# A change to a kernel

A Trainium2 kernel in raw Bass. Each change is traced through the code before it is run; then its result is given, and at the end why.

## The inputs

From the reference program:

~~~python
D_MODEL = 1024
BATCH = 1
SEQ = 512
DEPTH = 2
DEC_BATCH = 8
DEC_SEQ = 1
PAST_LEN = 4096
PAGE_SIZE = 128
N_AB = (DEPTH + 1) // 2
N_C = DEPTH // 2
EPS = 1e-6
D_A = D_MODEL // 2
CONV_W = 31
H_B = 4
D_BV = D_MODEL // 2
D_BK = D_BV // 2
DK_B = D_BK // H_B
DV_B = D_BV // H_B
GATE_RANK = 16
GATE_TAU = 16.0
GLA_CHUNK = 64
D_IN_AB = 2 * D_A + 2 * D_BK + 2 * D_BV + GATE_RANK
H_C = 16
D_NOPE = 64
D_ROPE = 32
D_V = 64
R_Q = 384
R_KV = 256
D_IN_C = R_Q + R_KV + D_ROPE
ROPE_BASE = 10000.0
MLA_SCALE = (D_NOPE + D_ROPE) ** -0.5
Q_BLOCK = 128
H_P = 8
N_KEYS = 128
N_EXPERTS = N_KEYS * N_KEYS
D_KEY = 256
D_HALF = D_KEY // 2
TOPK = 16
PEER_BLOCK = 128
kernel_name = 'hybrid_conv_gla_mla_peer_step'
~~~

The reference program's inputs, by name, type and shape:

~~~text
x_prompt: float32 [1, 512, 1024]
x_sample: float32 [8, 1, 1024]
cache_ckv: float32 [1, 320, 128, 256]
cache_kpe: float32 [1, 320, 128, 32]
state_conv: float32 [1, 8, 30, 512]
state_gla: float32 [1, 8, 4, 64, 128]
page_table: int32 [8, 32]
ab_norm: float32 [1, 1024]
ab_w_in: float32 [1, 1024, 2576]
conv_w: float32 [1, 31, 512]
conv_b: float32 [1, 512]
conv_ln_g: float32 [1, 512]
conv_ln_b: float32 [1, 512]
gla_w_gate: float32 [1, 16, 256]
gla_b_gate: float32 [1, 256]
gla_head_g: float32 [1, 128]
ab_w_out: float32 [1, 1024, 1024]
c_norm: float32 [1, 1024]
c_w_in: float32 [1, 1024, 672]
c_q_norm: float32 [1, 384]
c_kv_norm: float32 [1, 256]
c_w_q_b: float32 [1, 384, 1536]
c_w_uk: float32 [1, 256, 16, 64]
c_w_uv: float32 [1, 256, 16, 64]
c_w_out: float32 [1, 1024, 1024]
ffn_norm: float32 [2, 1024]
peer_w_q: float32 [2, 1024, 2048]
peer_keys: float32 [2, 8, 2, 128, 128]
peer_u: float32 [2, 16384, 1024]
peer_v: float32 [2, 16384, 1024]
final_norm: float32 [1024]
~~~

## The kernel

This version passes the check below. Parts that the changes do not touch are left out, as marked.

~~~python
from contextlib import ExitStack
import numpy as np
import concourse.bass as bass
from concourse import mybir
F32 = mybir.dt.float32
I32 = mybir.dt.int32
U32 = mybir.dt.uint32
ALU = mybir.AluOpType
ACT = mybir.ActivationFunctionType
AX = mybir.AxisListType
D_MODEL, SEQ, DEC_BATCH, PAST_LEN, PAGE = 1024, 512, 8, 4096, 128
EPS = 1e-6
D_A, CONV_W, H_B, D_BV, D_BK, DK_B, DV_B, GATE_RANK = 512, 31, 4, 512, 256, 64, 128, 16
GATE_TAU = 16.0
D_IN_AB = 2 * D_A + 2 * D_BK + 2 * D_BV + GATE_RANK
H_C, D_NOPE, D_ROPE, D_V, R_Q, R_KV = 16, 64, 32, 64, 384, 256
D_IN_C = R_Q + R_KV + D_ROPE
ROPE_BASE = 10000.0
MLA_SCALE = (D_NOPE + D_ROPE) ** -0.5
H_P, N_KEYS, D_KEY, D_HALF, TOPK = 8, 128, 256, 128, 16
# ... lines 21 to 23 left out
NT = SEQ // 128
# ... lines 25 to 39 left out
    def sem(name):
        made.append(nc.alloc_semaphore(prefix + name))
        return made[-1]
# ... lines 43 to 56 left out
def even_layer(nc, w, out, ident, x_sb):
    with ExitStack() as ctx:
        def sb(name, shape, dt=F32):
            return ctx.enter_context(nc.sbuf_tensor("a_" + name, shape, dt))
        sem = signals(nc, ctx, "a_")
# ... lines 62 to 90 left out
        own_seq = sb("own_seq", [DEC_BATCH, DEC_BATCH])
# ... lines 92 to 94 left out
        xs = scratch[:, 0:2 * D_MODEL].rearrange("p (b n) -> p b n", b=2)
# ... lines 96 to 124 left out
        def pair(t, rows=128):
            return t[0:rows, :].rearrange("p (b n) -> p b n", b=2)[:, :, 0:half]
        def halves(ap):
            return ap.rearrange("p (b n) -> p b n", b=2)
        def by_head(t, c, h):
            at = 512 * (h % 2) + 256 * (c % 2) + 128 * (h // 2)
            return ps[t][:, at:at + 128]
# ... lines 132 to 161 left out
        def _(sp):
            for (lo, hi), arrived in zip(W_IN_COLS, w_in_in):
                for k in range(KC):
                    sp.dma_start(w_in[:, k, lo:hi], w["ab_w_in"][0, 128 * k:128 * k + 128, lo:hi]).then_inc(arrived, 16)
            sp.dma_start(masks[:], w["level_masks"]).then_inc(masks_in, 16)
            sp.wait_ge(row_ps, NT + 1)
            sp.dma_start(w_out, w["ab_w_out"][0].rearrange("(k p) n -> p k n", p=128)).then_inc(w_out_in, 16)
# ... lines 169 to 171 left out
            sp.dma_start(out["new_conv_sample"][0, :, 0:PAD - 1, :], w["state_conv"][0, :, 1:PAD, :]).then_inc(stores, 16)
# ... lines 173 to 200 left out
        def _(act):
            act.dma_start(norm_col[:], w["ab_norm_cols"]).then_inc(small_in, 16)
            act.dma_start(conv_wc[:], w["conv_w_cols"]).then_inc(small_in, 16)
            act.dma_start(chan[:], w["chan_cols"]).then_inc(small_in, 16)
            act.dma_start(w_gate[:], w["gla_w_gate"][0]).then_inc(small_in, 16)
            act.dma_start(gate_b[:], w["gate_b_cols"]).then_inc(small_in, 16)
            act.dma_start(head_gain[:], w["gla_head_g"].to_broadcast([128, DV_B])).then_inc(small_in, 16)
            act.dma_start(own_seq[:], w["own_seq"]).then_inc(small_in, 16)
            act.dma_start(st_conv[:], w["state_conv_cols"]).then_inc(state_in, 16)
# ... lines 210 to 212 left out
            def channel_out(j):
# ... lines 214 to 219 left out
                elif j in (K0, K1):
                    ins = nc.scalar.copy(halves(kT[:, j - K0, :]), pair(src))
                elif j in (Q0, Q1):
# ... lines 223 to 264 left out
            for g in range(2):
                act.dma_start(s_smp[:, g], w["state_gla"][0, :, 2 * g:2 * g + 2].rearrange("b h k v -> (h k) b v")).then_inc(state_in, 16)
# ... lines 267 to 297 left out
        def _(dve):
# ... lines 299 to 304 left out
            for t in range(NT + 1):
                n = rows_of(t)
                nc.vector.tensor_tensor_reduce(u[0:n, 2 * (t % 2):2 * (t % 2) + 2, PAD:PAD + 512], x_sb[0:n, t, :].rearrange("p (a b) -> p a b", a=2),
                                               x_sb[0:n, t, :].rearrange("p (a b) -> p a b", a=2), 1.0 / D_MODEL, 0.0,
# ... lines 309 to 414 left out
            for c in range(NT):
# ... lines 416 to 418 left out
                for g in range(2):
                    for h in range(2):
                        rows = slice(64 * h, 64 * h + 64)
                        src = kv_bank(c)[rows, 256 * g + 128 * h:256 * g + 128 * h + 128]
                        if c == 0:
                            last = nc.vector.tensor_copy(state[rows, 1, g, :], src)
                        else:
                            last = nc.vector.scalar_tensor_tensor(out=state[rows, c + 1, g, :], in0=state[rows, c, g, :], scalar=bend[rows, g, c:c + 1],
# ... lines 427 to 447 left out
            def v_block(h):
                if h >= 2:
                    dve.wait_ge(skv_ps, h - 1)
                nc.vector.tensor_tensor(vblk[:, h % 2], bc(v[0:DEC_BATCH, NT, DV_B * h:DV_B * h + DV_B].unsqueeze(1), [DEC_BATCH, DEC_BATCH, DV_B]),
                                        bc(own_seq[:].unsqueeze(2), [DEC_BATCH, DEC_BATCH, DV_B]), ALU.mult).then_inc(vblk_ready, 1)
            v_block(0)
            v_block(1)
            for h in range(H_B):
                rows = slice(64 * (h % 2), 64 * (h % 2) + 64)
                dve.wait_ge(skv_ps, h + 1)
                dve.wait_ge(s_decayed, 2)
                nc.vector.tensor_tensor(s_smp[rows, h // 2], s_smp[rows, h // 2], ps[0][rows, :].rearrange("p (b v) -> p b v", b=DEC_BATCH), ALU.add).then_inc(skv_used, 1)
                if h + 2 < H_B:
                    v_block(h + 2)
            for h in range(H_B):
                dve.wait_ge(so_ps, h + 1)
                step(nc.vector.tensor_tensor(vblk[:, 0], ps[3][0:DEC_BATCH, :].rearrange("p (b v) -> p b v", b=DEC_BATCH),
                                             bc(own_seq[:].unsqueeze(2), [DEC_BATCH, DEC_BATCH, DV_B]), ALU.mult))
# ... lines 466 to 473 left out
        def _(pe):
            for t in range(NT + 1):
# ... lines 476 to 479 left out
                for k in range(KC):
                    last = nc.tensor.transpose(ps[2 + t % 2][:, 128 * k:128 * k + n], xs[0:n, t % 2, 128 * k:128 * k + 128], ident[0:n, 0:n])
                last.then_inc(xT_ps, 1)
            pe.wait_ge(xT_ready, NT + 1)
            def channel_job(j):
# ... lines 485 to 489 left out
                rows = GATE_RANK if j == GLOW else 128
                if j in (L0, L1):
                    pe.wait_ge(job_act, evacuated(GLOW)[1])
                for b in range(2):
                    dst = ps[j % 2][0:rows, 512 * b:512 * b + half]
# ... lines 495 to 497 left out
                    for k in range(KC):
                        last = nc.tensor.matmul(dst, w_in[:, k, JOB_COLS[j]:JOB_COLS[j] + rows], xT[:, k, half * b:half * b + half],
# ... lines 500 to 535 left out
            def last_rows():
                pe.wait_ge(xc_ready, 1)
                for c in range(4):
                    nc.tensor.transpose(ps[2][0:PAD, 128 * c:128 * c + 128], u[:, c, SEQ:SEQ + PAD], ident[:])
                    last = nc.tensor.transpose(ps[2][0:DEC_BATCH, 512 + 128 * c:512 + 128 * c + 128], u[:, c, PAD + SEQ:PAD + TOK], ident[:])
                last.then_inc(tail_ps, 1)
            for l in range(LEVELS + 1):
# ... lines 543 to 548 left out
                for cp in range(2):
# ... lines 550 to 552 left out
                    for c in (2 * cp, 2 * cp + 1):
                        for h in range(H_B):
                            rows = slice(64 * (h % 2), 64 * (h % 2) + 64)
                            last = nc.tensor.matmul(by_head(i % 2, c, h), k_[rows, h // 2, 128 * c:128 * c + 128],
                                                    q_[rows, h // 2, 128 * c:128 * c + 128], start=True, stop=True)
# ... lines 558 to 565 left out
            for c in range(NT):
                for g in range(2):
                    last = nc.tensor.transpose(ps[2][:, 256 * c + 128 * g:256 * c + 128 * g + 128], kD[:, g, 128 * c:128 * c + 128], ident[:])
            last.then_inc(kdt_ps, 1)
            pe.wait_ge(kdt_ready, 1)
            for g in range(2):
                last = nc.tensor.transpose(ps[2][0:DEC_BATCH, 128 * g:128 * g + 128], kT[:, g, SEQ:TOK], ident[:])
# ... lines 573 to 578 left out
            def b_transposed(t):
# ... lines 580 to 585 left out
                for c in range(4):
                    last = nc.tensor.transpose(ps[2][:, n * c:n * c + n], b_rows[0:n, t % 2, 128 * c:128 * c + 128], ident[0:n, 0:n])
                last.then_inc(bT_ps, 1)
            for t in range(NT):
# ... lines 590 to 593 left out
                for h in range(H_B):
                    rows = slice(64 * (h % 2), 64 * (h % 2) + 64)
                    dst = by_head(1 + 2 * (t % 2), 0, h)
                    last = nc.tensor.matmul(dst, attn[:, t // 2, h % 2, t % 2, 128 * (h // 2):128 * (h // 2) + 128], v[:, t, 128 * h:128 * h + 128], start=True, stop=(t == 0))
                    if t:
                        last = nc.tensor.matmul(dst, qB[rows, h // 2, 128 * t:128 * t + 128], state[rows, t, h // 2, :], start=False, stop=True)
# ... lines 600 to 605 left out
            for h in range(H_B):
                rows = slice(64 * (h % 2), 64 * (h % 2) + 64)
# ... lines 608 to 610 left out
                for b in range(2):
                    last = nc.tensor.matmul(ps[0][rows, 512 * b:512 * b + 512], k_rows[:, 64 * h:64 * h + 64],
# ... lines 613 to 615 left out
            for h in range(H_B):
                rows = slice(64 * (h % 2), 64 * (h % 2) + 64)
                if h:
                    pe.wait_ge(so_used, h)
                for b in range(2):
                    last = nc.tensor.matmul(ps[3][0:DEC_BATCH, 512 * b:512 * b + 512], qT[rows, h // 2, SEQ:TOK],
                                            s_smp[rows, h // 2, 4 * b:4 * b + 4, :].rearrange("p b v -> p (b v)"), start=True, stop=True)
# ... lines 623 to 636 left out
RING = 8
GROUP = 2
GROUPS = TOPK // GROUP
NEG = -3.0e38
def peer_layer(nc, w, layer, ident, x_sb):
    with ExitStack() as ctx:
        def sb(name, shape, dt=F32):
            return ctx.enter_context(nc.sbuf_tensor(f"p{layer}_{name}", shape, dt))
        def psum(name, shape):
            return ctx.enter_context(nc.psum_tensor(f"p{layer}_{name}", shape, F32))
        sem = signals(nc, ctx, f"p{layer}_")
        rows = sb("rows", [128, RING, 2 * D_MODEL])
        w_q = sb("w_q", [128, KC, H_P * D_KEY])
        keysT = sb("keysT", [128, 2 * H_P * N_KEYS])
        gain = sb("gain", [128, D_MODEL])
        zero = sb("zero", [128, 128])
        eps = sb("eps", [128, 1])
        iota16 = sb("iota16", [128, TOPK])
        spread = sb("spread", [DEC_BATCH, 128])
        gatherT = sb("gatherT", [128, DEC_BATCH])
        own_k = sb("own_k", [128, TOPK])
        x_cur = sb("x_cur", [128, D_MODEL])
        x_next = sb("x_next", [128, D_MODEL])
        xT = sb("xT", [128, KC, 128])
        xT_first = sb("xT_first", [128, KC, 128])
        sq = sb("sq", [128, D_MODEL])
# ... lines 663 to 687 left out
        ids_lo = sb("ids_lo", [128, TOPK // 2], U32)
        ids_hi = sb("ids_hi", [128, TOPK // 2], U32)
        gate = sb("gate", [128, TOPK])
        dots = sb("dots", [128, 4, GROUP])
        acts = sb("acts", [128, 4, GROUP])
        diag = sb("diag", [128, 4, GROUP, 128])
        acc = psum("acc", [128, D_MODEL])
        turn = psum("turn", [128, D_MODEL])
        q_bank = psum("q_bank", [128, 512])
        s_bank = psum("s_bank", [128, 512])
        loaded, w_q_first, w_q_in, zeroed = sem("loaded"), sem("w_q_first"), sem("w_q_in"), sem("zeroed")
        sq_ready, root_ready, xn_ready, xT_ps, xT_ready, xcur_ready = (sem("sq_ready"), sem("root_ready"), sem("xn_ready"), sem("xT_ps"), sem("xT_ready"), sem("xcur_ready"))
        q_ps, q_ready, s_ps, s_ready, routed, rel_ready, ex_ready = (sem("q_ps"), sem("q_ready"), sem("s_ps"), sem("s_ready"), sem("routed"), sem("rel_ready"), sem("ex_ready"))
        qT_ps, qT_ready, looked = sem("qT_ps"), sem("qT_ready"), sem("looked")
        rt, inv_ready, gates_ready, gate_copied = sem("rt"), sem("inv_ready"), sem("gates_ready"), sem("gate_copied")
# ... lines 703 to 708 stand in the diff
        R_STEPS = 18
        block = ctx.enter_context(nc.Block())
        @block.sync
        def _(sp):
            sp.dma_start(gain[:], w["ffn_norm"][layer:layer + 1, :].to_broadcast([128, D_MODEL])).then_inc(loaded, 16)
            sp.dma_start(iota16[:], w["iota16"]).then_inc(loaded, 16)
            sp.dma_start(spread[:], w["spread"]).then_inc(loaded, 16)
            sp.dma_start(gatherT[:], w["gatherT"]).then_inc(loaded, 16)
            sp.dma_start(own_k[:], w["own_k"]).then_inc(loaded, 16)
            sp.dma_start(keysT[:], w["keysT"][layer]).then_inc(loaded, 16)
            for heads, arrived in (((0, 1), w_q_first), ((1, H_P), w_q_in)):
                cols = slice(D_KEY * heads[0], D_KEY * heads[1])
                for k in range(KC):
                    sp.dma_start(w_q[:, k, cols], w["peer_w_q"][layer, 128 * k:128 * k + 128, cols]).then_inc(arrived, 16)
        @block.gpsimd
# ... lines 724 to 754 stand in the diff
                n = rows_of(t) if isinstance(t, int) else 128
                if not first:
                    act.wait_ge(xn_ready, t)
                    act.sem_inc(paced_act, 1)
                nc.scalar.activation(sq[0:n, :], x_sb[0:n, t, :] if isinstance(t, int) else x_sb[:, bass.ds(t, 1), :].rearrange("p a n -> p (a n)"),
                                     ACT.Square, scale=D_MODEL ** -0.5, accum_out=rstd[0:n, :]).then_inc(sq_ready, 1)
                act.wait_ge(sq_ready, t + 1)
                nc.scalar.activation(rstd[0:n, :], rstd[0:n, :], ACT.Sqrt, bias=eps[0:n, :]).then_inc(root_ready, 1)
# ... lines 763 to 778 left out
            def gelu(i, g):
                act.wait_ge(dotted, i + 1)
                nc.scalar.activation(acts[:, g % 4, :], dots[:, g % 4, :], ACT.Gelu).then_inc(gelud, 1)
            def first_window(h):
                a, b = 2 * h + 1, 2 * h + 2
                i = h * GROUPS
# ... lines 785 to 795 left out
                for g in range(5, GROUPS):
                    gelu(i + g, g)
                exps(b, 128)
            def window(t, h, n, opens=False):
                m = (t + 1) * H_P + h
                i = (t * H_P + h) * GROUPS
# ... lines 802 to 813 left out
                for g in range(3, GROUPS - 1):
                    gelu(i + g, g)
                exps(m, n)
                gelu(i + GROUPS - 1, GROUPS - 1)
# ... lines 818 to 836 left out
            for g in range(H_P // GROUP):
                gelu(NT * H_P * GROUPS + g, g)
        @block.vector
        def _(dve):
            def after(sem_, value):
                dve.wait_ge(sem_, value)
                dve.sem_inc(paced_dve, 1)
            def prepare(t, inverses, first=False):
                n = rows_of(t) if isinstance(t, int) else 128
# ... lines 846 to 850 left out
                nc.vector.scalar_tensor_tensor(out=x_next[0:n, :], in0=x_sb[0:n, t, :] if isinstance(t, int) else x_sb[:, bass.ds(t, 1), :].rearrange("p a n -> p (a n)"),
                                               scalar=rstd[0:n, :], in1=gain[0:n, :], op0=ALU.mult, op1=ALU.mult).then_inc(xn_ready, 1)
            def route(r, m, n, h, inverses):
# ... lines 854 to 889 left out
                def lookup():
# ... lines 891 to 896 left out
                    nc.vector.tensor_tensor(hit[0:n].rearrange("p c k j -> p (c k) j"), bc(splitf[0:n].rearrange("p c k -> p (c k)").unsqueeze(2), [n, 2 * TOPK, TOPK]),
                                            bc(iota16[0:n, :].unsqueeze(1), [n, 2 * TOPK, TOPK]), ALU.is_equal).then_inc(looked, 1)
# ... lines 899 to 903 left out
                    if n == 128:
                        dst = ids[:, bass.ds(m * TOPK, TOPK)] if not isinstance(m, int) else ids[:, m * TOPK:m * TOPK + TOPK]
                    else:
                        dst = smp[0:n, 0, bass.ds(h * TOPK, TOPK)]
                    nc.vector.scalar_tensor_tensor(out=dst, in0=sel[0:n, 0, :], scalar=float(N_KEYS), in1=sel[0:n, 1, :], op0=ALU.mult, op1=ALU.add).then_inc(routed, 1)
                def softmax():
# ... lines 910 to 912 left out
                    if n == 128:
                        dst = gates[:, bass.ds(m * TOPK, TOPK)] if not isinstance(m, int) else gates[:, m * TOPK:m * TOPK + TOPK]
                    else:
                        dst = smp[0:n, 1, bass.ds(h * TOPK, TOPK)]
                    nc.vector.tensor_scalar(dst, ex[0:n, :], ex_inv[0:n, :], None, ALU.mult).then_inc(gates_ready, 1)
                return [first8, next8, pairs, lookup], softmax
            def dot(n, g, table=TOPK // RING):
                for j in range(GROUP):
                    k = g * GROUP + j
                    dve.wait_ge(rows_in[k % RING], (n * table + k // RING + 1) * 16)
                    last = nc.vector.tensor_tensor_reduce(rows[:, k % RING, 0:D_MODEL], rows[:, k % RING, 0:D_MODEL], x_cur[:], 1.0, 0.0,
                                                          ALU.mult, ALU.add, dots[:, g % 4, j:j + 1])
                last.then_inc(dotted, 1)
            def weigh(i, g, wide=True):
                dve.wait_ge(gelud, i + 1)
                for j in range(GROUP):
                    k = g * GROUP + j
                    dst, unit = (diag[:, g % 4, j, :], ident[:]) if wide else (diag[:, g % 4, j, 0:DEC_BATCH], gatherT[:])
# ... lines 931 to 936 stand in the diff
                nc.vector.tensor_copy(dst[:], src).then_inc(sem_, 1)
            def take_gate(n, made):
                dve.wait_ge(gates_ready, made)
                after(diag_ready, n * GROUPS + 1)
                src = gates[:, n * TOPK:n * TOPK + TOPK] if isinstance(n, int) else gates[:, bass.ds(n * TOPK, TOPK)]
                nc.vector.tensor_copy(gate[:], src).then_inc(gate_copied, 1)
                dve.wait_ge(gate_copied, n + 1)
            def first_window(h):
# ... lines 945 to 948 left out
                for g in range(GROUPS):
                    dot(h, g)
                    if g == 0:
                        copy_ids(ids_hi, h, 8, hi_ready)
                    else:
                        weigh(h * GROUPS + g - 1, g - 1)
                    if 1 <= g < 5:
                        parts_a[g - 1]()
                    if g == 4:
                        dve.wait_ge(routed, b)
                        copy_ids(ids_lo, h + 1, 0, lo_ready)
# ... lines 960 to 963 left out
                weigh(h * GROUPS + GROUPS - 1, GROUPS - 1)
                softmax_b()
            def window(t, h, rows_next, last_head=False, made=None):
                n = t * H_P + h
                m = n + H_P
                parts, softmax = route(m, m, rows_next, h, (t + 1) * (H_P + 1) + h + 2)
                take_gate(n, n + 1 if made is None else made)
                for g in range(GROUPS):
# ... lines 972 to 978 stand in the diff
                        weigh(n * GROUPS + g - 1, g - 1)
                    if 3 <= g < 7:
                        parts[g - 3]()
                softmax()
                weigh(n * GROUPS + GROUPS - 1, GROUPS - 1)
            def next_x(t):
                dve.wait_ge(dotted, t * H_P * GROUPS)
                nc.vector.tensor_copy(x_cur[:], x_next[:]).then_inc(xcur_ready, 1)
                dve.wait_ge(xcur_ready, t + 1)
            def add_to_x(t):
                n = rows_of(t) if isinstance(t, int) else 128
                xt = x_sb[0:n, t, :] if isinstance(t, int) else x_sb[:, bass.ds(t, 1), :].rearrange("p a n -> p (a n)")
                dve.wait_ge(acc_ready, t + 1)
# ... lines 992 to 997 stand in the diff
            nc.vector.tensor_copy(x_cur[:], x_next[:]).then_inc(xcur_ready, 1)
            parts, softmax = route(0, 0, 128, 0, 2)
            for part in parts:
                part()
            dve.wait_ge(routed, 1)
            copy_ids(ids_lo, 0, 0, lo_ready)
            softmax()
            prepare(1, 3)
# ... lines 1006 to 1014 left out
                next_x(t + 1)
                add_to_x(t)
            prepare(NT, NT * (H_P + 1) + 1)
            with dve.Fori(0, H_P - 1) as h:
                window(NT - 1, h, DEC_BATCH)
            window(NT - 1, H_P - 1, DEC_BATCH, last_head=True)
            dve.wait_ge(spread_ps, 1)
            nc.vector.tensor_tensor(smp_hit[:], q_bank[:, 0:256].rearrange("p (a k) -> p a k", k=TOPK), bc(own_k[:].unsqueeze(1), [128, 2 * H_P, TOPK]), ALU.mult).then_inc(smp_step, 1)
# ... lines 1023 to 1028 stand in the diff
            dve.wait_ge(dotted, NT * H_P * GROUPS)
            nc.vector.tensor_copy(x_cur[:], turn[:, :]).then_inc(xcur_ready, 1)
            add_to_x(NT - 1)
            dve.wait_ge(xcur_ready, NT + 1)
            dve.wait_ge(gate_copied, NT * H_P + 1)
            for g in range(H_P // GROUP):
                dot(NT * H_P, g)
                if g:
                    weigh(NT * H_P * GROUPS + g - 1, g - 1, wide=False)
            weigh(NT * H_P * GROUPS + 3, 3, wide=False)
            add_to_x(NT)
        @block.tensor
        def _(pe):
            def transpose_x(t):
                n = rows_of(t) if isinstance(t, int) else 128
                pe.wait_ge(xn_ready, t + 1)
                for k in range(KC):
                    last = nc.tensor.transpose(turn[:, 128 * k:128 * k + n], x_next[0:n, 128 * k:128 * k + 128], ident[0:n, 0:n])
                last.then_inc(xT_ps, 1)
                pe.wait_ge(xT_ready, t + 1)
            def queries(m, h, n, first=False, src=xT):
                if not first:
                    pe.wait_ge(qT_ready, m)
                for k in range(KC):
                    cols = w_q[:, k, bass.ds(h * D_KEY, D_KEY)]
                    last = nc.tensor.matmul(q_bank[0:n, 0:D_KEY], src[:, k, 0:n], cols, start=(k == 0), stop=(k == KC - 1))
                last.then_inc(q_ps, 1)
            def transpose_q(m, n):
                pe.wait_ge(q_ready, m + 1)
                pe.sem_inc(paced_pe, 1)
                for c in range(2):
                    last = nc.tensor.transpose(q_bank[:, 256 + 128 * c:256 + 128 * c + n], q_rows[0:n, 128 * c:128 * c + 128], ident[0:n, 0:n])
                last.then_inc(qT_ps, 1)
            def scores(m, h, n, first=False):
# ... lines 1063 to 1065 left out
                for c in range(2):
                    last = nc.tensor.matmul(s_bank[0:n, 128 * c:128 * c + 128], qT[:, c, 0:n], keysT[:, bass.ds((2 * h + c) * N_KEYS, N_KEYS)], start=True, stop=True)
                last.then_inc(s_ps, 1)
            def open_acc(t, n):
                pe.wait_ge(acc_used, t + 1)
                for b in range(2):
                    nc.tensor.matmul(acc[0:n, 512 * b:512 * b + 512], zero[:, 0:n], keysT[:, 0:512], start=True, stop=False)
            def close_acc(n):
                for b in range(2):
                    last = nc.tensor.matmul(acc[0:n, 512 * b:512 * b + 512], zero[:, 0:n], keysT[:, 0:512], start=False, stop=True)
                last.then_inc(acc_ready, 1)
            def experts(i, g, n):
# ... lines 1078 to 1083 stand in the diff
                    last.then_inc(rows_used, 1)
            def first_window(h):
                a, b = 2 * h + 1, 2 * h + 2
                i = h * GROUPS
                queries(a, h + 1, 128, src=xT_first)
                transpose_q(a, 128)
                scores(a, h + 1, 128)
                experts(i, 0, 128)
# ... lines 1092 to 1097 left out
                for g in range(4, GROUPS):
                    experts(i + g, g, 128)
            def spread_sample():
                pe.wait_ge(gates_ready, (NT + 1) * H_P)
                pe.wait_ge(routed, (NT + 1) * H_P)
                nc.tensor.matmul(q_bank[:, 0:256], spread[:], smp[:].rearrange("p c n -> p (c n)"), start=True, stop=True)
                for b in range(2):
                    last = nc.tensor.matmul(turn[:, 512 * b:512 * b + 512], spread[:], x_next[0:DEC_BATCH, 512 * b:512 * b + 512], start=True, stop=True)
                last.then_inc(spread_ps, 1)
            def window(t, h, n, opens=False, before_last=None):
                m = (t + 1) * H_P + h
                i = (t * H_P + h) * GROUPS
# ... lines 1110 to 1119 left out
                for g in range(2, GROUPS):
                    if g == GROUPS - 1 and before_last:
# ... lines 1122 to 1152 left out
            for g in range(H_P // GROUP):
                experts(NT * H_P * GROUPS + g, g, DEC_BATCH)
            close_acc(DEC_BATCH)
def latent_projections(nc, w, out, ident, x_sb, smp):
    with ExitStack() as ctx:
        def sb(name, shape, dt=F32):
            return ctx.enter_context(nc.sbuf_tensor("c_" + name, shape, dt))
        sem = signals(nc, ctx, "c_")
# ... lines 1161 to 1164 left out
        w_out = sb("w_out", [128, KC, D_MODEL])
# ... lines 1166 to 1168 left out
        cos2 = sb("cos2", [128, NT + 1, D_ROPE])
        sin2 = sb("sin2", [128, NT + 1, D_ROPE])
        eps = sb("eps", [128, 1])
        causal = sb("causal", [128, 128])
        o = sb("o", [128, D_MODEL])
        rstd = sb("rstd", [128, 1])
        rstd2 = sb("rstd2", [128, 2])
        xs = sb("xs", [128, D_MODEL])
# ... lines 1177 to 1205 left out
        def _(sp):
            for dst, name in ((norm_col, "c_norm_cols"), (qn_col, "q_norm_cols"), (cos2, "cos2"), (sin2, "sin2"), (causal, "causal")):
                sp.dma_start(dst[:], w[name]).then_inc(small_in, 16)
            sp.dma_start(kv_gain[:], w["c_kv_norm"].to_broadcast([128, R_KV])).then_inc(small_in, 16)
            sp.dma_start(w_in[:], w["c_w_in"][0].rearrange("(k p) n -> p k n", p=128)).then_inc(w_in_in, 16)
            sp.dma_start(w_qb[:], w["c_w_q_b"][0].rearrange("(k p) n -> p k n", p=128)).then_inc(wqb_in, 16)
            sp.dma_start(w_uk[:], w["c_w_uk"][0].rearrange("(k p) h n -> p k (h n)", p=128)).then_inc(wuk_in, 16)
            sp.dma_start(w_uv[:], w["c_w_uv"][0].rearrange("(k p) h n -> p k (h n)", p=128)).then_inc(wuk_in, 16)
            sp.dma_start(w_out[:], w["c_w_out"][0].rearrange("(k p) n -> p k n", p=128)).then_inc(wout_in, 16)
# ... lines 1215 to 1229 left out
        def _(act):
            def mean_square(t):
# ... lines 1232 to 1236 left out
                nc.scalar.activation(o[0:n, :], x_sb[0:n, t, :], ACT.Square, scale=D_MODEL ** -0.5, accum_out=rstd[0:n, :]).then_inc(sq_ready, 1)
# ... lines 1238 to 1282 left out
        def _(dve):
# ... lines 1284 to 1288 left out
            def rotate(dst, src, n, heads, t, tmp):
                c = bc(cos2[0:n, t, :].unsqueeze(1), [n, heads, D_ROPE])
                nc.vector.tensor_tensor(tmp[0:n, 1, 0:heads, 0:16], src[:, :, 16:32], bc(sin2[0:n, t, 0:16].unsqueeze(1), [n, heads, 16]), ALU.mult)
                nc.vector.tensor_tensor(tmp[0:n, 1, 0:heads, 16:32], src[:, :, 0:16], bc(sin2[0:n, t, 16:32].unsqueeze(1), [n, heads, 16]), ALU.mult)
# ... lines 1293 to 1367 left out
        def _(pe):
            def turn_rows(t):
                n = rows_of(t)
                pe.wait_ge(xs_ready, t + 1)
                for k in range(KC):
                    last = nc.tensor.transpose(ps[3][:, 128 * k:128 * k + n], xs[0:n, 128 * k:128 * k + 128], ident[0:n, 0:n])
                last.then_inc(xT_ps, 1)
            def project(t, part):
                n = rows_of(t)
                at, lo, hi = ((0, 0, R_Q), (512, R_Q, D_IN_C))[part]
                if part == 0:
                    pe.wait_ge(xT_ready, t + 1)
                for k in range(KC):
                    last = nc.tensor.matmul(ps[0][0:n, at:at + hi - lo], xT[:, k, 0:n], w_in[:, k, lo:hi], start=(k == 0), stop=(k == KC - 1))
# ... lines 1382 to 1387 left out
            for t in range(NT + 1):
                n = rows_of(t)
                pe.wait_ge(lat_ready, t + 1)
                for c in range(3):
                    nc.tensor.transpose(ps[3][:, 128 * c:128 * c + n], cq[0:n, 128 * c:128 * c + 128], ident[0:n, 0:n])
                for c in range(2):
                    nc.tensor.transpose(ps[3][:, 512 + 128 * c:512 + 128 * c + n], ckv[0:n, t % 2, 128 * c:128 * c + 128], ident[0:n, 0:n])
                nc.tensor.transpose(ps[3][0:96, 768:768 + n], kz[0:n, t % 2, :], ident[0:n, 0:n]).then_inc(latT_ps, 1)
# ... lines 1396 to 1419 left out
                for h in range(H_C):
                    last = nc.tensor.transpose(ps[h // 8][0:96, 128 * (h % 8):128 * (h % 8) + 128], q[:, h, :], ident[:])
# ... lines 1422 to 1426 left out
                def scores(h):
# ... lines 1428 to 1432 left out
                    nc.tensor.matmul(dst[:, 128 * t:128 * t + 128], ident[:], causal[:], start=False, stop=True).then_inc(s_ps, 1)
                def turn(h):
# ... lines 1435 to 1438 left out
                    for b in range(t + 1):
                        last = nc.tensor.transpose(ps[1][:, 512 * (i % 2) + 128 * b:512 * (i % 2) + 128 * b + 128], prob[:, i % 2, 128 * b:128 * b + 128], ident[:])
# ... lines 1441 to 1459 left out
                for k in range(KC):
                    last = nc.tensor.transpose(ps[3][:, 128 * k:128 * k + 128], o[:, 128 * k:128 * k + 128], ident[:])
# ... lines 1462 to 1469 left out
def latent_sample(nc, w, ident, x_sb, smp):
    B, NQ = DEC_BATCH, 4
    BUFS = 3
    KEYS_8 = 8
    PIECES = NP // KEYS_8
    NB = B * PIECES
    with ExitStack() as ctx:
        def sb(name, shape, dt=F32):
            return ctx.enter_context(nc.sbuf_tensor("d_" + name, shape, dt))
        sem = signals(nc, ctx, "d_")
        w_ukT = sb("w_ukT", [128, H_C // 2, R_KV])
# ... lines 1481 to 1483 left out
        spread = sb("spread", [KEYS_8, 128])
        part = sb("part", [128, 1])
        row_ids = sb("row_ids", [128, NB], I32)
        four = sb("four", [128, NQ])
        ones = sb("ones", [128, 128])
        past = sb("past", [128, BUFS, PIECES, KEYS_8 * (R_KV + D_ROPE)])
        def latent(b, slot, c=None):
            at, n = (R_KV * (slot % KEYS_8), R_KV) if c is None else (R_KV * (slot % KEYS_8) + 128 * c, 128)
            return past[:, b % BUFS, slot // KEYS_8, at:at + n]
        W_OUT_IN = (B - 3) % BUFS
        w_out = past[:, W_OUT_IN].rearrange("p s r -> p (s r)")[:, 0:KC * D_MODEL].rearrange("p (k n) -> p k n", k=KC)
# ... lines 1495 to 1530 left out
        def _(sp):
            sp.dma_start(table[:], w["page_cols"]).then_inc(table_in, 16)
            sp.dma_start(spread[:], w["spread"]).then_inc(table_in, 16)
            sp.dma_start(part[:], w["sixteenth"]).then_inc(table_in, 16)
            sp.dma_start(w_ukT[:], w["w_ukT"]).then_inc(loaded, 16)
            sp.dma_start(four[:], w["four"]).then_inc(loaded, 16)
            sp.dma_start(self_row[:].rearrange("a b r -> a (b r)"), smp["ckv"][:]).then_inc(row_in, 16)
            sp.dma_start(w_uv[:], w["c_w_uv"][0].rearrange("(k p) h n -> p k (h n)", p=128)).then_inc(wout_in, 16)
            sp.wait_ge(o_ps, B - 2)
            sp.dma_start(w_out, w["c_w_out"][0].rearrange("(k p) n -> p k n", p=128)).then_inc(wout_in, 16)
        @block.gpsimd
        def _(pool):
# ... lines 1543 to 1545 left out
            for b in range(B):
                if b >= BUFS:
                    pool.wait_ge(o_ps, b - BUFS + 1)
                for g in range(PIECES):
                    nc.gpsimd.indirect_dma_start(out=past[:, b % BUFS, g, :], out_offset=None, in_=w["cache_rows"],
                                                 in_offset=bass.IndirectOffsetOnAxis(ap=row_ids[:, PIECES * b + g:PIECES * b + g + 1], axis=0)
# ... lines 1552 to 1580 left out
        def _(dve):
# ... lines 1582 to 1589 left out
            nc.vector.tensor_tensor(qpT[:], bc(src.unsqueeze(2), [128, B, NQ, H_C]), bc(four[:].unsqueeze(1).unsqueeze(3), [128, B, NQ, H_C]), ALU.mult).then_inc(qp_ready, 1)
            dve.wait_ge(self_ready, 1)
            dve.wait_ge(consts, 2)
            def largest(b):
# ... lines 1594 to 1596 left out
                nc.vector.tensor_scalar(dmx[:], ident[0:H_C, 0:H_C], mx[:], None, ALU.mult).then_inc(dmx_ready, 1)
# ... lines 1598 to 1651 left out
        def _(pe):
            pe.wait_ge(table_ready, 1)
            nc.tensor.matmul(m_bank[:, 256:256 + NB], spread[:], table_f[:], start=True, stop=True).then_inc(ids_ps, 1)
            pe.wait_ge(ids_ready, 1)
            qn = smp["qn"][:].rearrange("p h n -> p (h n)")
            for a in range(H_C // 2):
                last = nc.tensor.transpose(m_bank[:, 8 * a:8 * a + 8], qn[:, 128 * a:128 * a + 128], ident[0:B, 0:B])
            last.then_inc(qnT_ps, 1)
            for h in range(H_C):
                last = nc.tensor.transpose(turn[1][:, 8 * h:8 * h + 8], smp["qp"][:, h].rearrange("p a d -> p (a d)"), ident[0:B, 0:B])
# ... lines 1662 to 1664 left out
            for h in range(H_C):
                rows = slice(64 * (h % 2), 64 * (h % 2) + 64)
                for c in range(2):
                    at = 512 * (h % 2) + 64 * c + 8 * (h // 2)
                    last = nc.tensor.matmul(turn[0][:, at:at + 8], w_ukT[rows, h // 2, 128 * c:128 * c + 128], qnT[rows, h // 2, :], start=True, stop=True)
# ... lines 1670 to 1685 left out
            def turn_max(b):
                pe.wait_ge(m1_ready, b + 1)
                nc.tensor.transpose(m_bank[0:H_C, 0:128], m1[:], ident[:]).then_inc(m1T_ps, 1)
# ... lines 1689 to 1701 left out
            def turn_out(b):
                pe.wait_ge(o_used, b + 1)
                for c in range(2):
                    last = nc.tensor.transpose(o_bank[b % 2][:, R_KV + H_C * c:R_KV + H_C * c + H_C], o_n[:, 128 * c:128 * c + 128], ident[0:H_C, 0:H_C])
                last.then_inc(olT_ps, 1)
            for b in range(B):
                def turn_pages(g):
# ... lines 1709 to 1715 left out
                    for p in range(NQ):
                        for c in range(2):
                            last = nc.tensor.transpose(turn[1 - i % 2][:, 256 * p + 128 * c:256 * p + 128 * c + 128], latent(b, NQ * g + p, c), ident[:])
                    last.then_inc(turn_ps, 1)
                def group_scores(g):
                    i = b * G + g
                    pe.wait_ge(turn_act if i % 2 else turn_dve, i // 2 + 1)
                    at = NQ * H_C * g
                    nc.tensor.matmul(s_bank[:, at:at + NQ * H_C], kpeT[:, g, :], qpT[:, b].rearrange("p a h -> p (a h)"), start=True, stop=False)
                    for p in range(NQ):
                        for c in range(2):
                            last = nc.tensor.matmul(s_bank[:, at + H_C * p:at + H_C * p + H_C], ckvT[:, i % 2, 256 * p + 128 * c:256 * p + 128 * c + 128], qlT[:, c, b, :],
# ... lines 1728 to 1731 left out
                for g in range(G):
                    if g % 2 == 0:
                        pe.wait_ge(past_in[b % BUFS][g // 2], 16 * (b // BUFS + 1))
                    last = nc.tensor.transpose(turn[0][:, 128 * g:128 * g + 128], past[:, b % BUFS, g // 2, KEYS_8 * R_KV + 128 * (g % 2):KEYS_8 * R_KV + 128 * (g % 2) + 128], ident[:])
# ... lines 1736 to 1763 left out
            for h in range(H_C):
                rows = slice(64 * (h % 2), 64 * (h % 2) + 64)
                for c in range(2):
                    last = nc.tensor.matmul(m_bank[rows, 8 * (h // 2):8 * (h // 2) + 8], w_uv[:, c, 64 * h:64 * h + 64], olT[:, c, h, :], start=(c == 0), stop=(c == 1))
# ... lines 1768 to 1773 left out
def sample_buffers(nc, ctx):
    def sb(name, shape):
        return ctx.enter_context(nc.sbuf_tensor("smp_" + name, shape, F32))
    return {"ckv": sb("ckv", [DEC_BATCH, R_KV]), "ckvT": sb("ckvT", [128, 2, DEC_BATCH]), "kpeT": sb("kpeT", [96, DEC_BATCH]),
            "qn": sb("qn", [DEC_BATCH, H_C, D_NOPE]), "qp": sb("qp", [DEC_BATCH, H_C, 4, D_ROPE])}
def final_norm(nc, w, out, x_sb):
    with ExitStack() as ctx:
        gain = ctx.enter_context(nc.sbuf_tensor("f_gain", [128, D_MODEL], F32))
        eps = ctx.enter_context(nc.sbuf_tensor("f_eps", [128, 1], F32))
        sq = ctx.enter_context(nc.sbuf_tensor("f_sq", [128, D_MODEL], F32))
        rstd = ctx.enter_context(nc.sbuf_tensor("f_rstd", [128, NT + 1], F32))
        sem = signals(nc, ctx, "f_")
# ... lines 1786 to 1792 left out
        def _(sp):
            sp.dma_start(gain[:], w["final_norm"].unsqueeze(0).to_broadcast([128, D_MODEL])).then_inc(gain_in, 16)
# ... lines 1795 to 1800 left out
        def _(act):
            act.wait_ge(eps_set, 1)
            for t in range(NT + 1):
# ... lines 1804 to 1806 left out
                nc.scalar.activation(sq[0:n, :], x_sb[0:n, t, :], ACT.Square, scale=D_MODEL ** -0.5, accum_out=rstd[0:n, t:t + 1]).then_inc(sq_ready, 1)
# ... lines 1808 to 1819 left out
def constants():
    p = np.arange(128)
    masks = np.zeros((128, LEVELS + 1, 128), np.int32)
# ... lines 1823 to 1826 left out
    masks[:, LEVELS, :] = np.eye(128)
    pos = np.full((128, NT + 1), PAST_LEN, np.float32)
    pos[:, 0:NT] = 128 * np.arange(NT)[None, :] + p[:, None]
    inv = np.power(np.float32(ROPE_BASE), -np.arange(D_ROPE // 2, dtype=np.float32) / np.float32(D_ROPE // 2)).astype(np.float32)
    ang = (pos[:, :, None] * inv).astype(np.float32)
    cos, sin = np.cos(ang).astype(np.float32), np.sin(ang).astype(np.float32)
    return {"cos2": np.concatenate([cos, cos], axis=2), "sin2": np.concatenate([-sin, sin], axis=2),
            "causal": np.where(p[None, :] <= p[:, None], 0.0, NEG_MASK).astype(np.float32),
            "four": (p[:, None] // D_ROPE == np.arange(4)[None, :]).astype(np.float32),
            "ident": np.eye(128, dtype=np.float32), "level_masks": masks,
            "own_seq": np.eye(DEC_BATCH, dtype=np.float32),
            "iota16": np.tile(np.arange(TOPK, dtype=np.float32), (128, 1)),
            "spread": (p[None, :] // TOPK == np.arange(DEC_BATCH)[:, None]).astype(np.float32),
            "gatherT": (p[:, None] // TOPK == np.arange(DEC_BATCH)[None, :]).astype(np.float32),
            "sixteenth": (p % TOPK).astype(np.float32)[:, None],
            "own_k": (p[:, None] % TOPK == np.arange(TOPK)[None, :]).astype(np.float32)}
def laid_out(a):
    def cols(v):
        return np.ascontiguousarray(v.reshape(-1, 128).T)
    return {
        "ab_norm_cols": lambda: cols(a["ab_norm"][0]),
        "conv_w_cols": lambda: np.ascontiguousarray(a["conv_w"][0].reshape(CONV_W, 4, 128).transpose(2, 1, 0)),
        "chan_cols": lambda: np.ascontiguousarray(np.stack([cols(a[n][0]) for n in ("conv_b", "conv_ln_g", "conv_ln_b")], axis=1)),
        "gate_b_cols": lambda: cols(a["gla_b_gate"][0]),
        "c_norm_cols": lambda: cols(a["c_norm"][0]),
# ... lines 1852 to 1859 stand in the diff
    }
def program(nc, w, out):
    with ExitStack() as ctx:
        ident = ctx.enter_context(nc.sbuf_tensor("ident", [128, 128], F32))
        x_sb = ctx.enter_context(nc.sbuf_tensor("x_sb", [128, NT + 1, D_MODEL], F32))
        x_in = ctx.enter_context(nc.semaphore("x_in"))
        with nc.Block() as block:
            @block.sync
            def _(sp):
                sp.dma_start(ident[:], w["ident"]).then_inc(x_in, 16)
                for t in range(NT):
                    sp.dma_start(x_sb[:, t, :], w["x_prompt"][0, 128 * t:128 * t + 128, :]).then_inc(x_in, 16)
                sp.dma_start(x_sb[0:DEC_BATCH, NT, :], w["x_sample"][:, 0, :]).then_inc(x_in, 16)
                sp.wait_ge(x_in, 16 * (NT + 2))
        even_layer(nc, w, out, ident, x_sb)
        peer_layer(nc, w, 0, ident, x_sb)
        with ExitStack() as odd:
            smp = sample_buffers(nc, odd)
            latent_projections(nc, w, out, ident, x_sb, smp)
# ... lines 1879 to 1885 stand in the diff
         "new_conv_prompt": (1, 1, PAD, D_A), "new_conv_sample": (1, DEC_BATCH, PAD, D_A),
         "new_gla_prompt": (1, 1, H_B, DK_B, DV_B), "new_gla_sample": (1, DEC_BATCH, H_B, DK_B, DV_B)}
def kernel(**inputs):
    import concourse.bacc as _bacc
    from concourse import mybir as _mybir
    from concourse.bass_utils import run_bass_kernel_spmd as _run
    arrays = {name: np.ascontiguousarray(a) for name, a in inputs.items() if name in _USED}
    arrays.update((k, a) for k, a in constants().items() if k in _USED)
    arrays.update((k, f()) for k, f in laid_out({n: np.asarray(a) for n, a in inputs.items()}).items() if k in _USED)
# ... lines 1895 to 1900 left out
~~~

## The check

Each version is built for the chip and then run in the instruction-level simulator with its race detector on. The run must end, and the outputs must be finite and agree with the reference within bounds. A version can fail by a data race, a semaphore race, a deadlock, NaN or inf, wrong values, a read of memory that it has not written, or a refusal by the build. The simulator fills memory that was never written with NaN and refuses most reads of bytes that still belong to an earlier tile.

## Change 1, to the kernel above

~~~diff
--- before.py
+++ after.py
@@ -703,6 +703,7 @@
         lo_ready, hi_ready, paced = sem("lo_ready"), sem("hi_ready"), sem("paced")
         paced_dve, paced_pe, paced_act = sem("paced_dve"), sem("paced_pe"), sem("paced_act")
         rows_in = [sem(f"rows_in{i}") for i in range(RING)]
+        v_in = [sem(f"v_in{i}") for i in range(RING)]
         dotted, gelud, diag_ready, rows_used, acc_ready, acc_used = (sem("dotted"), sem("gelud"), sem("diag_ready"), sem("rows_used"), sem("acc_ready"), sem("acc_used"))
         spread_ps, smp_step = sem("spread_ps"), sem("smp_step")
         N_LOADED = 16 * 6
@@ -724,31 +725,45 @@
         def _(pool):
             nc.gpsimd.memset(zero[:], 0.0).then_inc(zeroed, 1)
             nc.gpsimd.memset(eps[:], EPS).then_inc(zeroed, 1)
-            def gather(k, table_ids):
-                nc.gpsimd.indirect_dma_start(out=rows[:, k % RING, :], out_offset=None, in_=w[f"peer_uv{layer}"],
+            def gather_u(k, table_ids):
+                nc.gpsimd.indirect_dma_start(out=rows[:, k % RING, 0:D_MODEL], out_offset=None, in_=w[f"peer_u{layer}"],
                                              in_offset=bass.IndirectOffsetOnAxis(ap=table_ids[:, k % 8:k % 8 + 1], axis=0)
                                              ).then_inc(rows_in[k % RING], 16)
-            def slot_free(n, k):
-                pool.wait_ge(rows_used, n * TOPK + k - RING + 1)
-                pool.sem_inc(paced, 1)
-            pool.wait_ge(lo_ready, 1)
+            def gather_v(k, table_ids):
+                nc.gpsimd.indirect_dma_start(out=rows[:, k % RING, D_MODEL:2 * D_MODEL], out_offset=None, in_=w[f"peer_v{layer}"],
+                                             in_offset=bass.IndirectOffsetOnAxis(ap=table_ids[:, k % 8:k % 8 + 1], axis=0)
+                                             ).then_inc(v_in[k % RING], 16)
+            def ids_for(n, k):
+                if k == 0:
+                    pool.wait_ge(lo_ready, n + 1)
+                    pool.sem_inc(paced, 1)
+                if k == 8:
+                    pool.wait_ge(hi_ready, n + 1)
+                    pool.sem_inc(paced, 1)
+                return ids_lo if k < 8 else ids_hi
             for k in range(TOPK):
-                if k == 8:
-                    pool.wait_ge(hi_ready, 1)
+                at = ids_for(0, k)
                 if k >= RING:
-                    pool.wait_ge(rows_used, k - RING + 1)
-                gather(k, ids_lo if k < 8 else ids_hi)
+                    pool.wait_ge(dotted, (k - RING) // GROUP + 1)
+                gather_u(k, at)
+                if k >= RING:
+                    pool.wait_ge(rows_used, k - RING + 2)
+                gather_v(k, at)
             with pool.Fori(1, NT * H_P) as n:
                 for k in range(TOPK):
-                    if k % 8 == 0:
-                        pool.wait_ge(lo_ready if k == 0 else hi_ready, n + 1)
-                        pool.sem_inc(paced, 1)
-                    slot_free(n, k)
-                    gather(k, ids_lo if k < 8 else ids_hi)
+                    at = ids_for(n, k)
+                    pool.wait_ge(dotted, n * GROUPS + (k - RING) // GROUP + 1)
+                    pool.sem_inc(paced, 1)
+                    gather_u(k, at)
+                    pool.wait_ge(rows_used, n * TOPK + k - RING + 2)
+                    pool.sem_inc(paced, 1)
+                    gather_v(k, at)
             pool.wait_ge(lo_ready, NT * H_P + 1)
             for k in range(H_P):
-                pool.wait_ge(rows_used, NT * H_P * TOPK + k - RING + 1)
-                gather(k, ids_lo)
+                pool.wait_ge(dotted, NT * H_P * GROUPS + (k - RING) // GROUP + 1)
+                gather_u(k, ids_lo)
+                pool.wait_ge(rows_used, NT * H_P * TOPK + k - RING + 2)
+                gather_v(k, ids_lo)
         @block.scalar
         def _(act):
             def prepare(t, first=False):
@@ -931,6 +946,10 @@
                     last = nc.vector.tensor_scalar(dst, unit, acts[:, g % 4, j:j + 1], gate[:, k:k + 1], ALU.mult, ALU.mult)
                 last.then_inc(diag_ready, 1)
             def copy_ids(dst, n, at, sem_):
+                if at:
+                    dve.wait_ge(rows_used, n * TOPK + 1)
+                elif not isinstance(n, int):
+                    dve.wait_ge(v_in[RING - 1], n * 16 * (TOPK // RING))
                 if not isinstance(n, int):
                     dve.sem_inc(paced_dve, 1)
                 src = ids[:, n * TOPK + at:n * TOPK + at + 8] if isinstance(n, int) else ids[:, bass.ds(n * TOPK + at, 8)]
@@ -972,7 +991,7 @@
                     dot(n, g)
                     if g == 0:
                         copy_ids(ids_hi, n, 8, hi_ready)
-                    if g == 3 and not last_head:
+                    if g == 4 and not last_head:
                         dve.wait_ge(routed, n + 2)
                         copy_ids(ids_lo, n + 1, 0, lo_ready)
                     if g:
@@ -992,6 +1011,7 @@
                 nc.vector.tensor_tensor(xt, xt, acc[0:n, :], ALU.add).then_inc(acc_used, 1)
             dve.sem_inc(diag_ready, 1)
             dve.sem_inc(acc_used, 1)
+            dve.sem_inc(rows_used, 1)
             dve.wait_ge(loaded, N_LOADED)
             prepare(0, 1, first=True)
             dve.wait_ge(xn_ready, 1)
@@ -1023,6 +1043,7 @@
             dve.wait_ge(smp_step, 1)
             nc.vector.tensor_reduce(smp_own[:], smp_hit[:], AX.X, ALU.add).then_inc(smp_step, 1)
             dve.wait_ge(smp_step, 2)
+            dve.wait_ge(v_in[RING - 1], 16 * (TOPK // RING) * NT * H_P)
             nc.vector.tensor_copy(ids_lo[:], smp_own[:, 0:H_P]).then_inc(lo_ready, 1)
             dve.wait_ge(diag_ready, NT * H_P * GROUPS + 1)
             nc.vector.tensor_copy(gate[:, 0:H_P], smp_own[:, H_P:2 * H_P]).then_inc(gate_copied, 1)
@@ -1078,6 +1099,9 @@
                 pe.wait_ge(diag_ready, i + 2)
                 for j in range(GROUP):
                     k = g * GROUP + j
+                    pe.wait_ge(v_in[k % RING], (i - g) * (16 * (TOPK // RING) // GROUPS) + 16 * (k // RING + 1))
+                    if not isinstance(i, int):
+                        pe.sem_inc(paced_pe, 1)
                     for b in range(2):
                         last = nc.tensor.matmul(acc[0:n, 512 * b:512 * b + 512], diag[:, g % 4, j, 0:n], rows[:, k % RING, D_MODEL + 512 * b:D_MODEL + 512 * b + 512],
                                                 start=False, stop=False)
@@ -1852,8 +1876,10 @@
         "q_norm_cols": lambda: cols(a["c_q_norm"][0]),
         "w_ukT": lambda: np.ascontiguousarray(a["c_w_uk"][0].reshape(R_KV, H_C // 2, 128).transpose(2, 1, 0)),
         "keysT": lambda: np.ascontiguousarray(a["peer_keys"].transpose(0, 4, 1, 2, 3)).reshape(2, N_KEYS, -1),
-        "peer_uv0": lambda: np.concatenate([a["peer_u"][0], a["peer_v"][0]], axis=1),
-        "peer_uv1": lambda: np.concatenate([a["peer_u"][1], a["peer_v"][1]], axis=1),
+        "peer_u0": lambda: np.ascontiguousarray(a["peer_u"][0]),
+        "peer_u1": lambda: np.ascontiguousarray(a["peer_u"][1]),
+        "peer_v0": lambda: np.ascontiguousarray(a["peer_v"][0]),
+        "peer_v1": lambda: np.ascontiguousarray(a["peer_v"][1]),
         "cache_rows": lambda: np.concatenate([a["cache_ckv"][0].reshape(-1, 8 * R_KV), a["cache_kpe"][0].reshape(-1, 8 * D_ROPE)], axis=1),
         "page_cols": lambda: np.ascontiguousarray(a["page_table"].reshape(-1, 8).T),
         "state_conv_cols": lambda: np.ascontiguousarray(a["state_conv"][0].reshape(DEC_BATCH, PAD, 4, 128).transpose(3, 2, 0, 1)),
@@ -1879,7 +1905,7 @@
             latent_sample(nc, w, ident, x_sb, smp)
         peer_layer(nc, w, 1, ident, x_sb)
         final_norm(nc, w, out, x_sb)
-_USED = ['ab_norm_cols', 'ab_w_in', 'ab_w_out', 'c_kv_norm', 'c_norm_cols', 'c_w_in', 'c_w_out', 'c_w_q_b', 'c_w_uk', 'c_w_uv', 'cache_rows', 'causal', 'chan_cols', 'conv_w_cols', 'cos2', 'ffn_norm', 'final_norm', 'four', 'gate_b_cols', 'gatherT', 'gla_head_g', 'gla_w_gate', 'ident', 'iota16', 'keysT', 'level_masks', 'own_k', 'own_seq', 'page_cols', 'peer_uv0', 'peer_uv1', 'peer_w_q', 'q_norm_cols', 'sin2', 'sixteenth', 'spread', 'state_conv', 'state_conv_cols', 'state_gla', 'w_ukT', 'x_prompt', 'x_sample']
+_USED = ['ab_norm_cols', 'ab_w_in', 'ab_w_out', 'c_kv_norm', 'c_norm_cols', 'c_w_in', 'c_w_out', 'c_w_q_b', 'c_w_uk', 'c_w_uv', 'cache_rows', 'causal', 'chan_cols', 'conv_w_cols', 'cos2', 'ffn_norm', 'final_norm', 'four', 'gate_b_cols', 'gatherT', 'gla_head_g', 'gla_w_gate', 'ident', 'iota16', 'keysT', 'level_masks', 'own_k', 'own_seq', 'page_cols', 'peer_u0', 'peer_u1', 'peer_v0', 'peer_v1', 'peer_w_q', 'q_norm_cols', 'sin2', 'sixteenth', 'spread', 'state_conv', 'state_conv_cols', 'state_gla', 'w_ukT', 'x_prompt', 'x_sample']
 _OUTS = {"y_prompt": (1, SEQ, D_MODEL), "y_sample": (DEC_BATCH, 1, D_MODEL),
          "new_ckv_prompt": (1, 1, SEQ, R_KV), "new_kpe_prompt": (1, 1, SEQ, D_ROPE),
          "new_ckv_sample": (1, DEC_BATCH, 1, R_KV), "new_kpe_sample": (1, DEC_BATCH, 1, D_ROPE),
~~~

### Trace

1. The diff in order.
- A new list `v_in` of eight semaphores, beside `rows_in`.
- The pool block: `gather` becomes `gather_u` (`rows[:, slot, 0:1024]`, table `peer_u{layer}`, `rows_in`) and `gather_v` (`rows[:, slot, 1024:2048]`, table `peer_v{layer}`, `v_in`). `gather_u` waits on `dotted`, and `gather_v` waits on `rows_used` with a constant one larger than before.
- `copy_ids`: a new DVE wait on `rows_used` for the high half, and on `v_in[RING - 1]` for the low half when `n` is a register value.
- `window` on DVE: the `ids_lo` copy moves from `g == 3` to `g == 4`.
- DVE start: `sem_inc(rows_used, 1)`. Before the sample ids copy: a wait on `v_in[7]`.
- `experts` on PE: a wait on `v_in` per `k`, and a `paced_pe` increment.
- `laid_out` and `_USED`: `peer_uv0/1` are replaced by `peer_u0/1` and `peer_v0/1`.

2. Names and tables. `w[f"peer_u{layer}"]` and `w[f"peer_v{layer}"]` need entries in `laid_out` and `_USED` for layers 0 and 1. All four are there. Each is a contiguous [16384, 1024] array, and each destination slice holds 1024 floats per partition. Indirect DMA belongs to GpSimd, which still issues it. Widths agree.

3. Units of `rows_used`. In `experts`, `last.then_inc(rows_used, 1)` is inside `for j`, so it counts once per `k`. With the DVE increment the value is 1 + matmul pairs finished.
- `gather_v(8)` of window 0: `k - RING + 2` = 2, so one pair is finished (k=0). It reuses slot 0. Right.
- Window n, k=0: 16n - 6, so 16n - 7 pairs are finished, the last being k=8 of window n-1, which is slot 0. Right.
- Window n, k=15: 16n + 9, so 16n + 8 pairs are finished, the last being k=7 of window n, slot 7. Right.

4. `dotted` counts once per group. Window n, k=0: 8n + (-8)//2 + 1 = 8n - 3, that is group 4 of window n-1, which read k=8 and 9. k=15: (7)//2 + 1 = 4, so 8n + 4, group 3, which read k=6 and 7. The U half of a slot is rewritten only after its dot. The dot also writes its product into `rows[..., 0:D_MODEL]`, and `dotted` follows it. The sample groups use the same formula with n = 32.

5. Can two gathers in flight share a `v_in` semaphore? `gather_v(k+8)` waits for the matmul of `k`, and that matmul first waits on `v_in[k % RING]`. With i - g = 8n, `(i - g) * (32 // 8)` = 32n, plus 16 or 32. For k=7 this is 32n + 16, for k=15 it is 32n + 32. Each slot's increments are separated. `rows_in` is separated likewise, by the `dotted` wait after the dot's own `rows_in` wait.

6. Is the DVE increment on `rows_used` a confusion of increments? The first wait it serves is `rows_used >= 1` on DVE. PE's first increment needs `weigh(0)`, which DVE issues after that. The pool's first wait is for 2 and needs both. No ambiguity shows.

7. The high-half wait. In window n at g=0, `copy_ids(ids_hi, n, 8, ...)` waits for `rows_used >= 16n + 1`, so all 16n pairs through window n-1 are finished. DVE issued `weigh` of group 7 of window n-1 at the end of that window, after `softmax()`, so PE can get there. The pool needs no new high ids to deliver k=15 of window n-1. This wait can be met, and it covers all readers of the old `ids_hi`.

8. The low-half wait. The call in the loops is `copy_ids(ids_lo, n + 1, 0, lo_ready)`, so inside it the parameter is n+1 and the wait is `v_in[7] >= (n + 1) * 16 * 2` = 32n + 32. Lane 7 gets 16 at k=7 and 16 at k=15 of each window. After window n-1 it stands at 32n, after k=7 of window n at 32n + 16, after k=15 at 32n + 32. So the wait asks that V row 15 of window n has landed, not row 7. Does anything before this point of DVE allow that?

9. First in `first_window` with h=0, target 32. At g=4 the order printed is `dot(h, 4)`, then `weigh(..+3, 3)` in the `else`, then `parts_a[3]()`, then the `g == 4` copy. `gather_v(15)` needs `rows_used >= 9`, eight pairs, groups 0 to 3. Their four weighs precede the wait. The PE lines that place groups 1 to 3 are left out, but nothing printed withholds them. This call can be satisfied.

10. Now `window`, whose order is different:
- `dot(n, g)`
- `if g == 4 and not last_head:` `dve.wait_ge(routed, n + 2)`, `copy_ids(ids_lo, n + 1, ...)`
- `if g:` `weigh(n * GROUPS + g - 1, g - 1)`

At g=4 DVE has issued weighs for groups 0, 1 and 2 only. Group 3's weigh stands after the copy.

11. Numbers for n = 24, the first trip of `dve.Fori(0, H_P - 1)` with `window(NT - 1, h, DEC_BATCH)`. Here n is a register expression, so the `elif not isinstance(n, int)` branch is taken.
- DVE waits for `v_in[7] >= 25 * 32` = 800.
- The value after window 23 is 768; k=7 of window 24 gives 784.
- The missing 16 come from `gather_v(15)`, which the pool issues after `rows_used >= 24*16 + 15 - 8 + 2` = 393.
- 393 = 1 + 392 pairs, the last being k=7, which is group 3 of window 24.
- `experts` for that group, i = 195, first does `pe.wait_ge(diag_ready, i + 2)` = 197.
- `diag_ready` is 1 (initial) + 24*8 + 3 = 196. The 197th is `weigh(195, 3)`, behind the DVE wait.

DVE waits on the pool, the pool on PE, and PE on DVE. No other engine raises `diag_ready` in the printed code.

12. Could the cycle be avoided in another way? Slot 7's V half cannot be refilled without the pool passing that wait, since the pool runs its waits in order. The move from g=3 to g=4 supplies the fourth dot, so `dotted` for `gather_u(15)` is met, but not the fourth weigh. An earlier window of the same shape in the left-out tile loop would stop in the same way.

13. Remaining places. The final wait `v_in[7] >= 32 * 32` = 1024 before the sample ids follows the last window's weighs, so by itself it can be met. The sample's V wait is 1024 + 16 for k < 8, which agrees with one gather per lane. The `paced_pe` increment has no printed wait on it. Space hardly changes, since only semaphores are added.

14. Weighing. The cyclic wait in `window` at g=4 is independent of timing: every schedule reaches it, in layer 0, before any later part runs. Memory orderings up to there close through `rows_used`, `dotted` and `v_in`, so no race is expected first. The forecast is that the simulator stops with DVE, pool and PE waiting on each other.

Verdict before the run: it deadlocks (chance of passing: 4 in 100).

### Result

The version failed with a data race.

~~~text
RaceCondition: Single-core race (core 0)
WRITE(p0_diag) without proper synchronization with prior op READ(p0_diag) which is PE instruction #1096, but this WRITE is only synchronized with PE instructions through #1094.
Prior Instruction I-3992 :  PE Matmult out=[dt.float32@p0_acc_set+512:[[1024, 128], [1, 512]]] in=[dt.float32@p0_rows_set+15872:[[16384, 128], [1, 512]], dt.float32@p0_diag_set+896:[[1024, 128], [1, 128]]] start_tensor_calc=False stop_tensor_calc=False tile_size=(128, 128) tile_position=(0, 0)  update:S[p0_rows_used]++1
Current Instruction I-2919 : DVE TensorScalarPtr out=[dt.float32@p0_diag_set+896:[[1024, 128], [1, 128]]] in=[dt.float32@ident_set:[[128, 128], [1, 128]], dt.float32@p0_acts_set+7:[[8, 128], [1, 1]], dt.float32@p0_gate_set+15:[[16, 128], [1, 1]]] op0=AluOpType.mult reverse0=False op1=AluOpType.mult reverse1=False apply_transpose=False is_tensor_scalar_addr=False is_scalar_tensor_tensor=False is_tensor_tensor_scan=False negate_second_output=False  update:S[p0_diag_ready]++1
~~~

## Trying a fix

The DVE write has gate+15 and diag+896: `weigh` of group 7, k=15, ring place 3. The PE read of diag+896 with rows+15872 is slot 7, hence group 3, k=7. Formerly `dot` of k=15 waited for a gather that had waited for k=7's matmul. `gather_u` now waits on `dotted`. The nearest PE order comes from `gather_v(14)`, `k - RING + 2` = 8: pairs through k=6, two matmuls earlier, #1094. `weigh` must wait for k=7; earlier groups get enough from pool order. The failing call likely had an integer index, since the register branch waits on `gather_v(15)`. That branch also causes step 11's deadlock; integer indices above 0 lack a V wait. Waiting for eight first-half V landings cures both without needing the fourth weigh.

~~~diff
--- before.py
+++ after.py
@@ -940,4 +940,8 @@
                 last.then_inc(dotted, 1)
             def weigh(i, g, wide=True):
+                if g == GROUPS - 1:
+                    dve.wait_ge(rows_used, (i - 3) * GROUP + 1)
+                    if not isinstance(i, int):
+                        dve.sem_inc(paced_dve, 1)
                 dve.wait_ge(gelud, i + 1)
                 for j in range(GROUP):
@@ -949,6 +953,9 @@
                 if at:
                     dve.wait_ge(rows_used, n * TOPK + 1)
-                elif not isinstance(n, int):
-                    dve.wait_ge(v_in[RING - 1], n * 16 * (TOPK // RING))
+                elif not isinstance(n, int) or n > 0:
+                    for lane in range(RING):
+                        dve.wait_ge(v_in[lane], n * 16 * (TOPK // RING) - 16)
+                        if not isinstance(n, int):
+                            dve.sem_inc(paced_dve, 1)
                 if not isinstance(n, int):
                     dve.sem_inc(paced_dve, 1)
~~~

For i = 8n + 7 the new wait is 16n + 9, the increment of k=7, whose weigh was issued earlier. The low-half wait is 32n + 16 per lane in window n, which needs only pairs of the previous window, so the step 11 cycle opens. Later V increments follow PE's wait on the counted ones. Risks are another order in left-out lines that rested on the old combined gather, and the extra register waits. Chance of passing: 77 in 100.

The patched version passed the check.

The pass confirms that the patch cures the reported race and opens step 11's cycle; it was not run on a chip. No run tested the eight lane waits or the integer branch alone. The sample's last `weigh` lacks the new wait, but `add_to_x(NT - 1)` waits on `acc_ready` before it, so that call needs none.

## Why change 1 failed

A ring place may be rewritten only after its last reader has finished. `diag` had no wait of its own: the row gather's wait on `rows_used`, passed on through `rows_in`, protected it. The rule comes from the message and the code; the Trainium skill's architecture page calls unsynchronised concurrent access a real hazard. Second rule: an engine must not wait for work that needs a result it issues later.

The trace in hindsight. No step visited `diag`. Step 4 checked `gather_u`'s new `dotted` wait only against the U half of `rows`, and step 14 then assumed "Memory orderings up to there close". Listing what DVE learns from `rows_in[7]` would have shown seven pairs, one short of k=7.

Step 9 applied target 32 to h=0. For an integer `n`, `elif not isinstance(n, int)` emits no wait. A register `n` there would have covered k=7 in that window, so this distinction mattered. The DVE lines that make the failing call are left out, so that it had an integer index is inferred.

Step 12 is wrong about the move from g=3 to g=4. `dot(n, g)` stands before the copy, so the fourth dot, group 3, was already issued at g=3. The move adds the fifth dot and the third weigh, and the fourth weigh is still missing.

The cycle of steps 10 and 11 recounts correctly, but it was not seen in a run, because the race stopped the simulation first. The patched version lacks it: `- 16` makes the target 784 on each lane. Step 14 ranked it first only because the race had been missed.

To carry over. When a wait before a gather is weakened or split, list every buffer whose reuse was ordered through that gather's completion, not only the gathered rows, and recount how far the consumer engine is still known to have run.
